# A change to a kernel

A Trainium2 kernel in Tile for eight cores. Each change is traced through the code before it is run; then its result is given, and at the end why.

## The inputs

From the reference program:

~~~python
D_MODEL = 1024
BATCH = 1
SEQ = 512
DEPTH = 1
D_CONV = D_MODEL // 2
CONV_W = 3
D_RWKV = D_MODEL // 2
HEAD_SIZE = 64
N_HEADS = D_RWKV // HEAD_SIZE
DECAY_LORA = 64
ICLR_LORA = 64
GATE_LORA = 128
GN_EPS = 64e-5
D_FF = 2816
RMS_EPS = 1e-6
COLS_A = 3 * D_CONV
COLS_B = 3 * D_RWKV + DECAY_LORA + ICLR_LORA + GATE_LORA
COLS_G = 2 * D_MODEL
COLS_IN = COLS_A + COLS_B + COLS_G
SPLIT_B = [D_RWKV, 2 * D_RWKV, 3 * D_RWKV, 3 * D_RWKV + DECAY_LORA, 3 * D_RWKV + DECAY_LORA + ICLR_LORA]
kernel_name = "hybrid_shortconv_rwkv7_macaron"
_first_inputs = setup_float32
_narrow_inputs = setup_float32
~~~

## The kernel

This version passes the check below. Parts that the changes do not touch are left out, as marked.

~~~python
import numpy as np
import ml_dtypes
import concourse.bass as bass
from concourse import mybir
F32 = mybir.dt.float32
BF = mybir.dt.bfloat16
I32 = mybir.dt.int32
ACT = mybir.ActivationFunctionType
ALU = mybir.AluOpType
C8 = ("core_a", "core_b", "hbm")
GROUPS = [list(range(8))]
T = 512
HW = 256
PW = HW + 4
NH = 2
CC = float(0.5 * np.exp(-0.5) * 64)
ECC = float(np.exp(CC))
EMC = float(np.exp(-CC))
LSC = float(0.5 * np.exp(-0.5))
def input_shard_spec():
    col = (None, None, C8)
# ... lines 22 to 34 left out
    same = lambda b: (s // b) == (t // b)
# ... lines 36 to 46 left out
def kernel(tc, ins, outs):
    nc = tc.nc
    out = outs[0]
    V, S, P, G, SP = nc.vector, nc.scalar, nc.tensor, nc.gpsimd, nc.sync
    cdram = nc.inline_tensor(consts(), name="cmats")
    with tc.sbuf_pool(name="w", bufs=1) as wp, \
# ... lines 53 to 68 stand in the diff
        wlo = sb([128, 64], BF, "wlo")
        wgu = sb([128, 64], BF, "wgu")
        xown = sb([128, 4, 128], BF, "xown")
        part = {h: sb([128, 8, HW], BF, f"part{h}") for h in range(NH)}
        xin = {h: part[h][:].rearrange("p (a b) f -> p a (b f)", a=2) for h in range(NH)}
        snd = {(s, h): sb([128, PW if s in "1xf" else HW], BF, f"snd{s}{h}") for s in "1ymxf" for h in range(NH)}
        rcv = {(s, h): sb([128, 8, PW if s in "1x" else HW], BF, f"rcv{s}{h}") for s in "1ymx" for h in range(NH)}
        for h in range(NH):
# ... lines 77 to 126 stand in the diff
        onf = sb([128, 128], F32, "onf")
        V.memset(onf[:], 1.0)
        idf = sb([128, 128], F32, "idf")
        V.tensor_copy(idf[:], ident)
        wrm = sb([1, 1], F32, "wrm")
# ... lines 132 to 138 stand in the diff
        V.tensor_scalar(pd[:, 7:8], pf[:, 16:17], -1.0, None, ALU.mult)
        V.tensor_scalar(pd[:, 8:9], pf[:, 16:17], -1.0, 1.0, ALU.mult, ALU.add)
        V.memset(pd[:, 9:10], CC)
        V.memset(pd[:, 10:11], -CC)
        rkm = sb([64, 64], BF, "rkm")
        V.tensor_scalar(rkm[:], ones[0:64, :], pf[0:64, 19:20], None, ALU.mult)
# ... lines 145 to 148 left out
        nsem = 2 * NH + 5 * NH
        with tc.collective(replica_groups=GROUPS, shared_outs=shared_outs, sems=nsem) as cc:
            sems = list(cc.sems)
            def rs_(s, h):
                sem = sems.pop()
                inc = cc.remote_dma_broadcast_einops(a2a[s, h], part[h][:], remote_sem=sem,
# ... lines 155 to 161 stand in the diff
            def ag_(s, h):
                sem = sems.pop()
                inc = cc.remote_dma_broadcast_einops(rcv[s, h][:], snd[s, h][:], remote_sem=sem,
                                                     repeat="R p f -> S p R f")
# ... lines 166 to 171 left out
            def rsqrt(xs, name):
                n, w = xs.shape
                it = tp.tile([n, w], I32, name="rq_i")
                V.tensor_scalar(it[:], xs.bitcast(I32), 1, None, ALU.logical_shift_right)
                y = tp.tile([n, w], I32, name="rq_s")
                V.tensor_scalar(y[:], it[:], -1, 0x5F3759DF, ALU.mult, ALU.add)
                hx = tp.tile([n, w], F32, name="rq_h")
                V.tensor_scalar(hx[:], xs, -0.5, None, ALU.mult)
                y = y[:].bitcast(F32)
                for i in range(2):
                    t = tp.tile([n, w], F32, name="rq_t")
                    V.tensor_tensor(t[:], y, y, ALU.mult)
                    V.tensor_tensor(t[:], t[:], hx[:], ALU.mult)
                    y2 = wp.tile([n, w], F32, name=name) if i == 1 else tp.tile([n, w], F32, name="rq_y")
                    V.scalar_tensor_tensor(y2[:], t[:], 1.5, y, ALU.add, ALU.mult)
# ... lines 187 to 210 stand in the diff
                    S.activation(th[0:mw], gs[0:mw, 0, :], ACT.Tanh, scale=0.5)
                    gu = tp.tile([128, HW], F32, name="gu2")
                    V.tensor_tensor(gu[0:mw], gs[0:mw, 0, :], gs[0:mw, 1, :], ALU.mult)
                    V.scalar_tensor_tensor(hb[0:mw, m, :], th[0:mw], 1.0, gu[0:mw], ALU.add, ALU.mult)
                for j2 in range(4):
                    ps = pa.tile([128, 2, HW], F32, name="gu")
# ... lines 217 to 223 stand in the diff
                rs_(s, h)
            def send_x(s, h, xf, gcol):
                t = snd[s, h]
# ... lines 227 to 233 stand in the diff
                V.tensor_tensor(t[:, HW + 2:PW], ps[:, 0:2], t[:, HW:HW + 2], ALU.subtract)
                ag_(s, h)
            def recv_tok(s, h):
                ss = tp.tile([128, 2], F32, name="ssum")
                V.tensor_reduce(ss[:], rcv[s, h][:, :, HW:PW].rearrange("p r (b a) -> p a r b", b=2),
                                mybir.AxisListType.XY, ALU.add)
                se = tp.tile([128, 2], F32, name="sse")
                V.tensor_scalar(se[:], ss[:], 1.0 / 1024, 1e-6, ALU.mult, ALU.add)
                return rsqrt(se[:], f"rt{h}")
            def recv_rs(s, h):
# ... lines 244 to 249 stand in the diff
                for a in range(2):
                    sqx = tp.tile([128, 1024], BF, name="of")
                    S.activation(sqx[:], xin[h][:, a, :], ACT.Square, accum_out=ssx[:, a:a + 1])
                sex = tp.tile([128, 2], F32, name="sse")
                V.tensor_scalar(sex[:], ssx[:], 1.0 / 1024, 1e-6, ALU.mult, ALU.add)
                for k2 in range(4):
                    pst = pb.tile([128, 2, HW], BF, name="sm")
                    for i in range(2):
                        for a in range(2):
                            k = 2 * k2 + i
                            P.transpose(pst[:, i, a * 128:(a + 1) * 128], xin[h][:, a, k * 128:(k + 1) * 128], ident)
                    for i in range(2):
# ... lines 262 to 288 stand in the diff
                    V.tensor_tensor(pbuf[j][:, o:o + HW], ps[:, 0, :], rs[:], ALU.mult)
                return rs
            def gate_stage(h, rs):
                for j in (5, 6):
                    ps = pa.tile([128, 2, HW], F32, name="gu")
                    for k in range(8):
                        P.matmul(ps[:, 0, :], lhsT=win[:, k, j, :], rhs=rcv["1", h][:, k, 0:HW], start=(k == 0), stop=(k == 7))
                    gs = tp.tile([128, HW], F32, name="gg")
                    V.tensor_tensor(gs[:], ps[:, 0, :], rs[:], ALU.mult)
                    gt = sb([128, HW], F32, f"gt{j}{h}")
                    S.activation(gt[:], gs[:], ACT.Tanh, scale=0.5)
                    gates[j, h] = gt
# ... lines 301 to 504 stand in the diff
                    ba = tp.tile([128, 2], F32, name="ba")
                    V.bn_aggr(ba[:], bs[:])
                    V.tensor_scalar(gve[:, a:a + 1], ba[:, 1:2], 64e-5, None, ALU.add)
                    ygn.append((yps, ba))
                rstd = rsqrt(gve[:], "rstd")
                for a in range(2):
                    V.tensor_scalar(ytok[:, a, :], ygn[a][0][:, 0:64], ygn[a][1][:, 0:1], rstd[:, a:a + 1], ALU.subtract, ALU.mult)
                pst = pb.tile([128, 512], BF, name="sm")
                for a in range(2):
                    P.transpose(pst[0:64, a * 128:(a + 1) * 128], ytok[:, a, :], ident)
                yy = tb(64, "yy", F32)
                V.tensor_tensor(yy[:], pst[0:64, 0:HW], A1[:], ALU.mult)
# ... lines 517 to 524 stand in the diff
                m1 = tp.tile([128, HW], F32, name="m1")
                V.scalar_tensor_tensor(m1[:], gates[5, h][:], 1.0, ya[:, 0:HW], ALU.add, ALU.mult)
                m2 = tp.tile([128, HW], F32, name="m2")
                V.scalar_tensor_tensor(m2[:], gates[6, h][:], 1.0, yb[:, 0:HW], ALU.add, ALU.mult)
                V.tensor_tensor(snd["m", h][:], m1[:], m2[:], ALU.add)
                ag_("m", h)
                ps = pa.tile([128, 2, HW], F32, name="gu")
                for k in range(8):
                    P.matmul(ps[:, 0, :], lhsT=wo[:, k, :], rhs=rcv["m", h][:, k, :], start=(k == 0), stop=(k == 7))
# ... lines 534 to 548 stand in the diff
                rs = recv_rs("x", h)
                ffn("ffn2", 2, h, lambda k, h=h: rcv["x", h][:, k, 0:HW], rs)
            for h in range(NH):
                hs = slice(h * HW, (h + 1) * HW)
                V.scalar_tensor_tensor(x3[:, hs], rs_sum(2, h), 0.25, x2[:, hs], ALU.mult, ALU.add)
                send_x("f", h, x3[:, hs], pf[:, 25:26])
            for h in range(NH):
                rsf = recv_tok("f", h)
                for a in range(2):
                    cs = slice(a * 128, (a + 1) * 128)
                    pst = pb.tile([128, 1024], BF, name="sm")
                    for k in range(8):
                        P.transpose(pst[:, k * 128:(k + 1) * 128], rcv["f", h][:, k, cs], ident)
                    of = tp.tile([128, 1024], BF, name="of")
# ... lines 563 to 566 left out
~~~

## The check

Each version is built for the chip and then run in the instruction-level simulator with its race detector on. The run must end, and the outputs must be finite and agree with the reference within bounds. A version can fail by a data race, a semaphore race, a deadlock, NaN or inf, wrong values, a read of memory that it has not written, or a refusal by the build. The simulator fills memory that was never written with NaN and refuses most reads of bytes that still belong to an earlier tile. Tile gives a tile its slot at its first write; tiles of one tag take their slots in the order in which the code first writes them, while other ready work may be reordered; a deadlock over slots is found when the kernel is built. The race detector takes semaphore waits and drains, with what follows from them, as order. Queue order serves between TensorE's matmuls and transposes, except in the row-tile case below; on another engine it does not order a compute instruction's write after an earlier compute instruction's read, whatever the distance. It also counts as data races, when nothing orders them, two engines on one PSUM bank and 32-partition quadrant, reads included; two matmuls from different row tiles of one tiling mode into one bank and quadrant; and two Pool instructions in which different Q7 cores both read or both write the same 16 partitions, the cores being counted from each operand's start partition. A wait on an engine's compute instruction covers its earlier compute instructions. Most reads of SBUF or PSUM bytes last written under another tensor's name are refused, padding included.

## Change 1, to the kernel above

~~~diff
--- before.py
+++ after.py
@@ -53,16 +53,17 @@
          tc.sbuf_pool(name="tmp", bufs=2) as tp, \
          tc.sbuf_pool(name="wk", bufs=1) as kp_, \
          tc.psum_pool(name="pa", bufs=3) as pa, \
-         tc.psum_pool(name="pb", bufs=4) as pb:
+         tc.psum_pool(name="pb", bufs=4) as pb, \
+         tc.psum_pool(name="px", bufs=1) as px:
         def sb(shape, dt, name):
             return wp.tile(shape, dt, name=name)
         xg1 = sb([128, 8, T], BF, "xg1")
         cm = sb([128, 9, 128], BF, "cm")
         prm = sb([128, 32], BF, "prm")
         pf = sb([128, 32], F32, "pf")
-        W = {}
-        for f in ("ffn1", "ffn2"):
-            W[f] = (sb([128, 8, 352], BF, f + "g"), sb([128, 8, 352], BF, f + "u"), sb([128, 3, 1024], BF, f + "d"))
+        wg = sb([128, 8, 352], BF, "wg")
+        wu = sb([128, 8, 352], BF, "wu")
+        wd = sb([128, 3, 1024], BF, "wd")
         win = sb([128, 8, 7, 128], BF, "win")
         wab = sb([128, 8, 128], BF, "wab")
         wo = sb([128, 8, 128], BF, "wo")
@@ -77,50 +78,61 @@
             rcv["f", h] = rcv["1", h]
         a2a = {(s, h): rcv[k, h][:] for s, k in ((1, "y"), (2, "m")) for h in range(NH)}
         pid = SP.partition_id()
-        SP.dma_start(out=cm[:], in_=cdram[:])
-        for h in range(NH):
-            SP.dma_start(out=xin[h],
-                         in_=ins["x"][0, h * HW:(h + 1) * HW, :].rearrange("(a p) d -> p a d", p=128))
-            if h == 0:
-                SP.dma_start(out=prm[:, 0:8], in_=ins["ffn1_norm"][0].rearrange("(k p) -> p k", p=128))
-                for (t_, n) in ((W["ffn1"][0], "ffn1_w_gate"), (W["ffn1"][1], "ffn1_w_up")):
-                    SP.dma_start(out=t_[:], in_=ins[n][0].rearrange("(k p) c -> p k c", p=128))
+        def col(ap):
+            return ap.rearrange("(p o) -> p o", o=1)
+        def load_x(h):
+            SP.dma_start(out=xin[h], in_=ins["x"][0, h * HW:(h + 1) * HW, :].rearrange("(a p) d -> p a d", p=128))
+        def load_gu(f, k0, k1):
+            for (t_, n) in ((wg, "_w_gate"), (wu, "_w_up")):
+                SP.dma_start(out=t_[:, k0:k1, :],
+                             in_=ins[f + n][0, k0 * 128:k1 * 128, :].rearrange("(k p) c -> p k c", p=128))
         def load_down(f):
-            d = W[f][2]
-            SP.dma_start(out=d[:, 0:2, :], in_=ins[f + "_w_down"][0, 0:256, :].rearrange("(k p) c -> p k c", p=128))
-            SP.dma_start(out=d[0:96, 2, :], in_=ins[f + "_w_down"][0, 256:352, :])
+            SP.dma_start(out=wd[:, 0:2, :], in_=ins[f + "_w_down"][0, 0:256, :].rearrange("(k p) c -> p k c", p=128))
+            SP.dma_start(out=wd[0:96, 2, :], in_=ins[f + "_w_down"][0, 256:352, :])
+        V.memset(prm[:, 8:32], 0.0)
+        mub = ins["mu_b"][0]
+        smalls = [lambda j=j: SP.dma_start(out=prm[0:64, 8 + j:9 + j], in_=col(mub[bass.ds(pid * 64 + 512 * j, 64)]))
+                  for j in range(3)]
+        smalls.append(lambda: SP.dma_start(out=prm[:, 11:13], in_=mub[1536:1792].rearrange("(k p) -> p k", p=128)))
+        for j, n in enumerate(("w0", "a0", "k_k", "k_a", "ln_x_w", "ln_x_b")):
+            smalls.append(lambda j=j, n=n: SP.dma_start(out=prm[0:64, 13 + j:14 + j], in_=col(ins[n][0])))
+        smalls.append(lambda: SP.dma_start(out=prm[0:64, 19:20], in_=col(ins["r_k"][0, 0])))
+        smalls.append(lambda: SP.dma_start(out=prm[64:128, 20:23], in_=ins["conv_w"][0].rearrange("w c -> c w")))
+        smalls.append(lambda: SP.dma_start(out=prm[:, 24:25], in_=col(ins["ffn2_norm"][0])))
+        smalls.append(lambda: SP.dma_start(out=prm[:, 25:26], in_=col(ins["final_norm"])))
+        smalls.append(lambda: SP.dma_start(out=wlo[0:64, :], in_=ins["w_decay_up"][0]))
+        smalls.append(lambda: SP.dma_start(out=wlo[64:128, :], in_=ins["w_iclr_up"][0]))
+        smalls.append(lambda: SP.dma_start(out=wgu[:], in_=ins["w_gate_up"][0]))
+        def sm_(n):
+            for _ in range(n):
+                if smalls:
+                    smalls.pop(0)()
+        SP.dma_start(out=cm[:, 0, :], in_=cdram[:, 0, :])
+        load_x(0)
+        SP.dma_start(out=prm[:, 0:8], in_=ins["ffn1_norm"][0].rearrange("(k p) -> p k", p=128))
+        for (t_, n) in ((wg, "_w_gate"), (wu, "_w_up")):
+            for k0 in (0, 4):
+                SP.dma_start(out=t_[:, k0:k0 + 4, :],
+                             in_=ins["ffn1" + n][0, k0 * 128:k0 * 128 + 512, :].rearrange("(k p) c -> p k c", p=128))
+        load_x(1)
         load_down("ffn1")
         SP.dma_start(out=xown[:], in_=ins["x"][0, :, bass.ds(pid * 128, 128)].rearrange("(a p) d -> p a d", p=128))
-        V.memset(prm[:, 8:32], 0.0)
+        SP.dma_start(out=prm[:, 23:24], in_=col(ins["mix_norm"][0]))
         win_s = ins["w_in"][0].rearrange("(k p) c -> p k c", p=128)
-        for j in range(3):
+        SP.dma_start(out=win[:, :, 3:5, :].rearrange("p k a b -> p k (a b)"), in_=win_s[:, :, 3072:3328])
+        sm_(2)
+        for j in (1, 0, 2):
             SP.dma_start(out=win[:, :, j, 0:64], in_=win_s[:, :, bass.ds(pid * 64 + 1536 + 512 * j, 64)])
+            sm_(2)
             SP.dma_start(out=win[:, :, j, 64:128], in_=win_s[:, :, bass.ds(pid * 64 + 512 * j, 64)])
-        SP.dma_start(out=win[:, :, 3:5, :].rearrange("p k a b -> p k (a b)"), in_=win_s[:, :, 3072:3328])
+            sm_(2)
+        sm_(8)
+        SP.dma_start(out=cm[:, 1:9, :], in_=cdram[:, 1:9, :])
         for j in range(2):
             SP.dma_start(out=win[:, :, 5 + j, :], in_=win_s[:, :, bass.ds(pid * 128 + 3328 + 1024 * j, 128)])
-        def col(ap):
-            return ap.rearrange("(p o) -> p o", o=1)
-        mub = ins["mu_b"][0]
-        for j in range(3):
-            SP.dma_start(out=prm[0:64, 8 + j:9 + j], in_=col(mub[bass.ds(pid * 64 + 512 * j, 64)]))
-        SP.dma_start(out=prm[:, 11:13], in_=mub[1536:1792].rearrange("(k p) -> p k", p=128))
-        for j, n in enumerate(("w0", "a0", "k_k", "k_a", "ln_x_w", "ln_x_b")):
-            SP.dma_start(out=prm[0:64, 13 + j:14 + j], in_=col(ins[n][0]))
-        SP.dma_start(out=prm[0:64, 19:20], in_=col(ins["r_k"][0, 0]))
-        SP.dma_start(out=prm[64:128, 20:23], in_=ins["conv_w"][0].rearrange("w c -> c w"))
-        SP.dma_start(out=prm[:, 23:24], in_=col(ins["mix_norm"][0]))
-        SP.dma_start(out=prm[:, 24:25], in_=col(ins["ffn2_norm"][0]))
-        SP.dma_start(out=prm[:, 25:26], in_=col(ins["final_norm"]))
-        SP.dma_start(out=wlo[0:64, :], in_=ins["w_decay_up"][0])
-        SP.dma_start(out=wlo[64:128, :], in_=ins["w_iclr_up"][0])
-        SP.dma_start(out=wgu[:], in_=ins["w_gate_up"][0])
         SP.dma_start(out=wab[0:64], in_=ins["w_out_b"][0].rearrange("(r p) c -> p r c", p=64))
         SP.dma_start(out=wab[64:128], in_=ins["w_out_a"][0].rearrange("(r p) c -> p r c", p=64))
         SP.dma_start(out=wo[:], in_=ins["w_o"][0].rearrange("(k p) c -> p k c", p=128))
-        for (t_, n) in ((W["ffn2"][0], "ffn2_w_gate"), (W["ffn2"][1], "ffn2_w_up")):
-            SP.dma_start(out=t_[:], in_=ins[n][0].rearrange("(k p) c -> p k c", p=128))
-        load_down("ffn2")
         ident = cm[:, 0, :]
         ones = sb([128, 64], BF, "ones")
         V.memset(ones[:], 1.0)
@@ -132,7 +144,9 @@
         V.memset(wrm[:], 0.0)
         S.activation(wrm[:], wrm[:], ACT.Exp)
         V.tensor_copy(pf[:, 0:8], prm[:, 0:8])
-        V.tensor_copy(pf[:, 8:26], prm[:, 8:26])
+        V.tensor_copy(pf[:, 23:24], prm[:, 23:24])
+        V.tensor_copy(pf[:, 8:23], prm[:, 8:23])
+        V.tensor_copy(pf[:, 24:26], prm[:, 24:26])
         pd = sb([128, 16], F32, "pd")
         V.tensor_scalar(pd[:, 0:5], pf[:, 8:13], -1.0, 1.0, ALU.mult, ALU.add)
         V.tensor_scalar(pd[:, 5:7], pf[:, 13:15], 0.5, None, ALU.mult)
@@ -155,7 +169,7 @@
                                                      rearrange="R p S f -> S p R f")
                 cc.wait_inc(sem, inc, acquire=[a2a[s, h]], acquire_for_writing=[part[h][:]])
             def rs_sum(s, h):
-                ps = pb.tile([128, 512], F32, name="sm")
+                ps = px.tile([128, 512], F32, name="xx")
                 for r in range(8):
                     P.matmul(ps[:, 0:HW], lhsT=ident, rhs=a2a[s, h][:, r, :], start=(r == 0), stop=(r == 7))
                 return ps[:, 0:HW]
@@ -187,24 +201,37 @@
                     y = y2[:]
                 return y
             def spread(rs, n, name):
-                ps = pb.tile([128, 512], F32, name="sm")
+                ps = px.tile([128, 512], F32, name="xx")
                 for a in range(2):
                     bc = tp.tile([128, 128], F32, name="bc")
                     S.activation(bc[:, 0:n], onf[:, 0:n], ACT.Copy, scale=rs[:, a:a + 1])
                     P.matmul(ps[0:n, a * 128:(a + 1) * 128], lhsT=bc[:, 0:n], rhs=idf[:], start=True, stop=True)
+                if name is None:
+                    return ps[0:n, 0:HW]
                 o = wp.tile([n, HW], F32, name=name)
                 S.copy(o[:], ps[0:n, 0:HW])
                 return o
-            def ffn(f, s, h, xgf, rs):
-                wg, wu, wd = W[f]
+            def ffn(f, s, h, xgf, rs, khalf=False):
                 hb = sb([128, 3, HW], BF, f"hb{h}")
+                pss = [pa.tile([128, 2, HW], F32, name="gu") for _ in range(3)]
+                mws = (128, 128, 96)
+                ks = [range(0, 4), range(4, 8)] if khalf else [range(8)]
+                def mm(m, i, kr):
+                    w = (wg, wu)[i]
+                    for k in kr:
+                        P.matmul(pss[m][0:mws[m], i, :], lhsT=w[:, k, m * 128:m * 128 + mws[m]], rhs=xgf(k),
+                                 start=(k == 0), stop=(k == 7))
+                if khalf:
+                    for i in range(2):
+                        for kr in ks:
+                            for m in range(3):
+                                mm(m, i, kr)
                 for m in range(3):
-                    mw = 128 if m < 2 else 96
-                    ps = pa.tile([128, 2, HW], F32, name="gu")
-                    for i, w in enumerate((wg, wu)):
-                        for k in range(8):
-                            P.matmul(ps[0:mw, i, :], lhsT=w[:, k, m * 128:m * 128 + mw], rhs=xgf(k),
-                                     start=(k == 0), stop=(k == 7))
+                    mw = mws[m]
+                    ps = pss[m]
+                    if not khalf:
+                        for i in range(2):
+                            mm(m, i, range(8))
                     gs = tp.tile([128, 2, HW], F32, name="gs")
                     V.tensor_tensor(gs[0:mw], ps[0:mw], rs[0:mw].unsqueeze(1).broadcast_to([mw, 2, HW]), ALU.mult)
                     th = tp.tile([128, HW], F32, name="th")
@@ -217,7 +244,7 @@
                     for i in range(2):
                         j = 2 * j2 + i
                         for m in range(3):
-                            mw = 128 if m < 2 else 96
+                            mw = mws[m]
                             P.matmul(ps[:, i, :], lhsT=wd[0:mw, m, j * 128:(j + 1) * 128], rhs=hb[0:mw, m, :],
                                      start=(m == 0), stop=(m == 2))
                     ev(j2, part[h][:, 2 * j2:2 * j2 + 2, :], ps[:])
@@ -227,7 +254,7 @@
                 V.tensor_scalar(t[:, 0:HW], xf, gcol, None, ALU.mult)
                 sq = tp.tile([128, HW], BF, name="sq")
                 S.activation(sq[:], xf, ACT.Square)
-                ps = pb.tile([128, 512], F32, name="sm")
+                ps = px.tile([128, 512], F32, name="xx")
                 for a in range(2):
                     P.matmul(ps[:, a:a + 1], lhsT=sq[:, a * 128:(a + 1) * 128], rhs=ones[:, 0:1], start=True, stop=True)
                 V.tensor_copy(t[:, HW:HW + 2], ps[:, 0:2])
@@ -244,6 +271,14 @@
                 return spread(recv_tok(s, h), 128, f"rs{h}")
             x0 = sb([128, T], F32, "x0")
             x1 = x2 = x3 = x0
+            def post1(h):
+                hs = slice(h * HW, (h + 1) * HW)
+                pst = px.tile([128, 512], BF, name="xx")
+                for a in range(2):
+                    P.transpose(pst[:, a * 128:(a + 1) * 128], xown[:, 2 * h + a, :], ident)
+                V.tensor_copy(x0[:, hs], pst[:, 0:HW])
+                V.scalar_tensor_tensor(x1[:, hs], rs_sum(1, h), 0.25, x0[:, hs], ALU.mult, ALU.add)
+                send_x("1", h, x1[:, hs], pf[:, 23:24])
             rs1 = []
             for h in range(NH):
                 ssx = tp.tile([128, 2], F32, name="ssx")
@@ -262,27 +297,23 @@
                         k = 2 * k2 + i
                         V.tensor_scalar(xg1[:, k, h * HW:(h + 1) * HW], pst[:, i, :], pf[:, k:k + 1], None, ALU.mult)
                 rs1.append(spread(rsqrt(sex[:], f"rt{h}"), 128, f"rs{h}"))
-                ffn("ffn1", 1, h, lambda k, h=h: xg1[:, k, h * HW:(h + 1) * HW], rs1[h])
-                if h == 0:
-                    pst = pb.tile([128, 512], BF, name="sm")
-                    for a in range(4):
-                        P.transpose(pst[:, a * 128:(a + 1) * 128], xown[:, a, :], ident)
-                    V.tensor_copy(x0[:], pst[:])
+                ffn("ffn1", 1, h, lambda k, h=h: xg1[:, k, h * HW:(h + 1) * HW], rs1[h], khalf=(h == 0))
+                post1(h)
             pbuf = [sb([128, 2 + T], BF, f"pbuf{j}") for j in range(5)]
             cubuf = sb([128, 2 + T], BF, "cubuf")
             for t_ in pbuf + [cubuf]:
                 V.memset(t_[:, 0:2], 0.0)
-            st = {"S": None}
+            st = {}
             zst = sb([64, 64], BF, "zst")
             V.memset(zst[:], 0.0)
-            qtz = [sb([64, 384], BF, f"qtz{a}") for a in range(2)]
-            for t_ in qtz:
-                V.memset(t_[:], 0.0)
+            st["S"] = zst
+            qtz = sb([64, 2, 384], BF, "qtz")
+            V.memset(qtz[:], 0.0)
             gates = {}
             def w_in_stage(h):
                 rs = recv_rs("1", h)
                 o = 2 + h * HW
-                for j in (1, 0, 2, 3, 4):
+                for j in (3, 1, 0, 2, 4):
                     ps = pa.tile([128, 2, HW], F32, name="gu")
                     for k in range(8):
                         P.matmul(ps[:, 0, :], lhsT=win[:, k, j, :], rhs=rcv["1", h][:, k, 0:HW], start=(k == 0), stop=(k == 7))
@@ -301,204 +332,237 @@
             def conv_stage(h):
                 o = 2 + h * HW
                 u = slice(64, 128)
-                V.tensor_tensor(cubuf[u, o:o + HW], pbuf[1][u, o:o + HW], pbuf[2][u, o:o + HW], ALU.mult)
+                G.tensor_tensor(cubuf[u, o:o + HW], pbuf[1][u, o:o + HW], pbuf[2][u, o:o + HW], ALU.mult)
                 a = tp.tile([128, HW], F32, name="cva")
-                V.tensor_scalar(a[u], cubuf[u, o:o + HW], pf[u, 22:23], None, ALU.mult)
+                G.tensor_scalar(a[u], cubuf[u, o:o + HW], pf[u, 22:23], None, ALU.mult)
                 V.scalar_tensor_tensor(a[u], cubuf[u, o - 1:o - 1 + HW], pf[u, 21:22], a[u], ALU.mult, ALU.add)
                 V.scalar_tensor_tensor(a[u], cubuf[u, o - 2:o - 2 + HW], pf[u, 20:21], a[u], ALU.mult, ALU.add)
-                V.tensor_tensor(snd["y", h][u, :], a[u], pbuf[0][u, o:o + HW], ALU.mult)
+                G.tensor_tensor(snd["y", h][u, :], a[u], pbuf[0][u, o:o + HW], ALU.mult)
             def kt_(shape, dt, name):
                 return kp_.tile(shape, dt, name=name)
-            def mix(j, n, h, name):
+            def tb(n, name, dt=BF, w=HW):
+                return kp_.tile([n, w], dt, name=name)
+            def mix(j, n, h, name, eng=None):
                 o = 2 + h * HW
                 d = tp.tile([128, HW], BF, name="mixd")
-                V.tensor_scalar(d[0:n], pbuf[j][0:n, o - 1:o - 1 + HW], pf[0:n, 8 + j:9 + j], None, ALU.mult)
-                m = kt_([128, HW], BF, name)
+                (eng or V).tensor_scalar(d[0:n], pbuf[j][0:n, o - 1:o - 1 + HW], pf[0:n, 8 + j:9 + j], None, ALU.mult)
+                m = kt_([128, HW], BF, f"{name}{h}")
                 V.scalar_tensor_tensor(m[0:n], pbuf[j][0:n, o:o + HW], pd[0:n, j:j + 1], d[0:n], ALU.mult, ALU.add)
                 return m
-            def tb(n, name, dt=BF, w=HW):
-                return kp_.tile([n, w], dt, name=name)
+            id64 = cm[0:64, 0, 0:64]
             def wkv(h):
                 L = slice(0, 64)
-                k_ = mix(1, 64, h, "mk")
-                r_ = mix(0, 64, h, "mr")
-                v_ = mix(2, 64, h, "mv")
                 lo = mix(3, 128, h, "ml")
-                gg = mix(4, 128, h, "mg")
                 th = tb(64, "thw")
                 S.activation(th[:], lo[0:64], ACT.Tanh)
                 zps = pb.tile([128, 512], F32, name="sm")
                 P.matmul(zps[0:64, 0:HW], lhsT=wlo[0:64, :], rhs=th[:], start=True, stop=True)
-                aps = pb.tile([128, 512], F32, name="sm")
-                P.matmul(aps[0:64, 0:HW], lhsT=wlo[64:128, :], rhs=lo[64:128], start=True, stop=True)
+                P.matmul(zps[0:64, HW:512], lhsT=wlo[64:128, :], rhs=lo[64:128], start=True, stop=True)
                 zt = tb(64, "zt", F32)
                 S.activation(zt[:], zps[0:64, 0:HW], ACT.Tanh, bias=pd[0:64, 5:6], scale=0.5)
                 at = tb(64, "at")
-                S.activation(at[:], aps[0:64, 0:HW], ACT.Tanh, bias=pd[0:64, 6:7], scale=0.5)
+                S.activation(at[:], zps[0:64, HW:512], ACT.Tanh, bias=pd[0:64, 6:7], scale=0.5)
                 lw = tb(64, "lw", F32)
                 V.tensor_scalar(lw[:], zt[:], -LSC, -LSC, ALU.mult, ALU.add)
                 Lc = tb(64, "Lc", F32)
                 V.tensor_tensor_scan(Lc[:], smask[:], lw[:], 0.0, ALU.mult, ALU.add)
-                Db = kt_([64, 4, 65], F32, "Db")
-                V.memset(Db[:, :, 0:1], ECC)
-                S.activation(Db[:, :, 1:65], Lc[:].rearrange("p (c t) -> p c t", t=64), ACT.Exp, bias=pd[0:64, 9:10])
-                Di = tb(64, "Di", F32)
-                S.activation(Di[:], Lc[:], ACT.Exp, bias=pd[0:64, 10:11], scale=-1.0)
-                dcs = kt_([64, 4], F32, "dcs")
-                V.tensor_scalar(dcs[:], Db[:, :, 64], EMC, None, ALU.mult)
-                kkr = tb(64, "kkr")
-                V.tensor_scalar(kkr[:], k_[L], pf[L, 15:16], None, ALU.mult)
+                k_ = mix(1, 64, h, "mk")
                 ksq = tb(64, "ksq")
-                V.tensor_tensor(ksq[:], kkr[:], kkr[:], ALU.mult)
-                nps = pb.tile([128, 512], F32, name="sm")
+                S.activation(ksq[:], k_[L], ACT.Square, scale=pf[L, 15:16])
+                nps = px.tile([128, 512], F32, name="xx")
                 for a in range(2):
                     P.matmul(nps[:, a:a + 1], lhsT=ksq[:, a * 128:(a + 1) * 128], rhs=ones[0:64, 0:1], start=True, stop=True)
                 kse = tp.tile([128, 2], F32, name="sse")
                 V.tensor_scalar(kse[:], nps[:, 0:2], 1e-24, None, ALU.max)
-                rn = spread(rsqrt(kse[:], "rnt"), 64, "rn")
+                kkr = tb(64, "kkr")
+                V.tensor_scalar(kkr[:], k_[L], pf[L, 15:16], None, ALU.mult)
+                rn = spread(rsqrt(kse[:], "rnt"), 64, None)
+                Db = kt_([64, 4, 66], BF, f"Db{h}")
+                V.memset(Db[:, :, 1:2], ECC)
+                S.activation(Db[:, :, 2:66], Lc[:].rearrange("p (c t) -> p c t", t=64), ACT.Exp, bias=pd[0:64, 9:10])
+                Di = tb(64, "Di")
+                S.activation(Di[:], Lc[:], ACT.Exp, bias=pd[0:64, 10:11], scale=-1.0)
+                dcs = kt_([64, 4], F32, f"dcs{h}")
+                V.tensor_scalar(dcs[:], Db[:, :, 65], EMC, None, ALU.mult)
                 kk = tb(64, "kk")
-                V.tensor_tensor(kk[:], kkr[:], rn[:], ALU.mult)
+                V.tensor_tensor(kk[:], kkr[:], rn, ALU.mult)
                 icn = tb(64, "icn")
                 V.tensor_scalar(icn[:], at[:], -0.5, -0.5, ALU.mult, ALU.add)
+                idn = tb(64, "idn")
+                V.tensor_tensor(idn[:], icn[:], Di[:], ALU.mult)
+                bn = kt_([64, HW], BF, f"bn{h}")
+                V.tensor_tensor(bn[:], kk[:], idn[:], ALU.mult)
+                AR = kt_([64, 2, 2, 128], BF, f"AR{h}")
+                pc = lambda ap: ap.rearrange("p a (c t) -> p a c t", t=64)
+                pc2 = lambda ap: ap.rearrange("p (a c t) -> p a c t", a=2, t=64)
+                D4 = Db[:].rearrange("p (a c) t -> p a c t", a=2)
+                V.tensor_tensor(pc(AR[:, :, 0, :]), pc2(kk[:]), D4[:, :, :, 1:65], ALU.mult)
+                r_ = mix(0, 64, h, "mr")
+                V.tensor_tensor(pc(AR[:, :, 1, :]), pc2(r_[L]), D4[:, :, :, 2:66], ALU.mult)
                 kf = tb(64, "kf")
                 V.tensor_scalar(kf[:], icn[:], pd[L, 7:8], pd[L, 8:9], ALU.mult, ALU.add)
-                kp = tb(64, "kp")
+                kp = kt_([64, HW], BF, f"kp{h}")
                 V.tensor_tensor(kp[:], k_[L], kf[:], ALU.mult)
-                bt = tb(64, "bt")
-                V.tensor_tensor(bt[:], kk[:], icn[:], ALU.mult)
-                AR = kt_([64, 2, 2, 128], BF, "AR")
-                c4 = lambda ap: ap.rearrange("p (a c t) -> p a c t", a=2, t=64)
-                D4 = Db[:].rearrange("p (a c) t -> p a c t", a=2)
-                for a in range(2):
-                    cs = slice(a * 128, (a + 1) * 128)
-                    sp = lambda ap: ap[:, cs].rearrange("p (c t) -> p c t", t=64)
-                    V.tensor_tensor(AR[:, a, 0, :].rearrange("p (c t) -> p c t", t=64), sp(kk), Db[:, 2 * a:2 * a + 2, 0:64], ALU.mult)
-                    V.tensor_tensor(AR[:, a, 1, :].rearrange("p (c t) -> p c t", t=64), sp(r_[L]), Db[:, 2 * a:2 * a + 2, 1:65], ALU.mult)
-                bn = kt_([64, HW], BF, "bn")
-                V.tensor_tensor(bn[:], bt[:], Di[:], ALU.mult)
-                kt = kt_([64, HW], BF, "kt")
+                kt = kt_([64, HW], BF, f"kt{h}")
                 V.tensor_tensor(kt[:], kp[:], Di[:], ALU.mult)
-                rk = tb(64, "rk")
-                V.tensor_tensor(rk[:], r_[L], kp[:], ALU.mult)
-                bps = pb.tile([128, 512], F32, name="sm")
-                P.matmul(bps[0:64, 0:HW], lhsT=rkm[:], rhs=rk[:], start=True, stop=True)
-                gt = tb(128, "gth")
-                S.activation(gt[:], gg[:], ACT.Tanh, scale=0.5)
-                sg = tb(128, "sg")
-                V.tensor_scalar(sg[:], gt[:], 0.5, 0.5, ALU.mult, ALU.add)
-                gps = pb.tile([128, 512], F32, name="sm")
-                P.matmul(gps[0:64, 0:HW], lhsT=wgu[:], rhs=sg[:], start=True, stop=True)
-                bv = tb(64, "bv", F32)
-                V.tensor_tensor(bv[:], bps[0:64, 0:HW], v_[L], ALU.mult)
-                A1 = kt_([64, HW], F32, "A1")
-                V.tensor_scalar(A1[:], gps[0:64, 0:HW], pf[L, 17:18], None, ALU.mult)
-                B1 = kt_([64, HW], F32, "B1")
-                V.scalar_tensor_tensor(B1[:], bv[:], pf[L, 18:19], gps[0:64, 0:HW], ALU.add, ALU.mult)
-                pairs = []
-                for a in range(2):
-                    cs = slice(a * 128, (a + 1) * 128)
+                v_ = mix(2, 64, h, "mv")
+                cs = [slice(a * 128, (a + 1) * 128) for a in range(2)]
+                scs, NMs, ESs = [], [], []
+                for a in range(2):
                     sc = pb.tile([128, 4, 128], F32, name="sm")
-                    P.matmul(sc[:, 0:2, :], lhsT=bn[:, cs], rhs=AR[:, a], start=True, stop=True)
-                    P.matmul(sc[:, 2:4, :], lhsT=kt[:, cs], rhs=AR[:, a], start=True, stop=True)
                     nn = pb.tile([128, 512], F32, name="sm")
-                    P.matmul(nn[:, 0:128], lhsT=AR[:, a, 0, :], rhs=bn[:, cs], start=True, stop=True)
-                    NM = kt_([128, 5, 128], BF, f"NM{a}")
-                    V.tensor_tensor(NM[:, 1:5, :], sc[:, 0:1, :].broadcast_to([128, 4, 128]), cm[:, 4:8, :], ALU.mult)
+                    P.matmul(nn[:, 0:128], lhsT=AR[:, a, 0, :], rhs=bn[:, cs[a]], start=True, stop=True)
+                    P.matmul(sc[:, 0:2, :], lhsT=bn[:, cs[a]], rhs=AR[:, a], start=True, stop=True)
+                    P.matmul(sc[:, 2:4, :], lhsT=kt[:, cs[a]], rhs=AR[:, a], start=True, stop=True)
+                    NM = kt_([128, 2, 128], BF, f"NM{a}{h}")
                     V.tensor_tensor(NM[:, 0, :], nn[:, 0:128], cm[:, 8, :], ALU.mult)
-                    A3 = kt_([128, 3, 128], BF, f"A3{a}")
-                    V.tensor_tensor(A3[:], sc[:, 1:4, :], cm[:, 1:4, :], ALU.mult)
-                    tps = pb.tile([128, 4, 64], BF, name="sm")
-                    P.transpose(tps[:, 0, :], AR[:, a, 0, :], cm[0:64, 0, 0:64])
-                    P.transpose(tps[:, 1, :], bn[:, cs], cm[0:64, 0, 0:64])
-                    P.transpose(tps[:, 2, :], kt[:, cs], cm[0:64, 0, 0:64])
-                    P.transpose(tps[:, 3, :], v_[L, cs], cm[0:64, 0, 0:64])
-                    tok = kt_([128, 5, 64], BF, f"tok{a}")
-                    S.copy(tok[:, 0, :], tps[:, 0, :])
-                    S.copy(tok[:, 2:5, :], tps[:, 1:4, :])
-                    pairs.append((NM, A3, tok))
-                inv = []
-                for a in range(2):
-                    NM, A3, tok = pairs[a]
-                    q1 = kt_([128, 2, 2, 128], BF, f"q1{a}")
+                    V.tensor_tensor(NM[:, 1, :], sc[:, 0, :], cm[:, 4, :], ALU.mult)
+                    ES = kt_([128, 4, 128], BF, f"ES{a}{h}")
+                    S.copy(ES[:], sc[:])
+                    NMs.append(NM)
+                    ESs.append(ES)
+                q1s = []
+                for a in range(2):
+                    NM = NMs[a]
                     ps = pb.tile([128, 2, 128], F32, name="sm")
                     P.matmul(ps[:, 0], lhsT=NM[:, 1, :], rhs=NM[:, 0, :], start=True, stop=True)
                     P.matmul(ps[:, 1], lhsT=NM[:, 0, :], rhs=NM[:, 1, :], start=True, stop=True)
-                    V.tensor_tensor(q1[:, :, 1, :], NM[:, 0:2, :], cm[:, 0:1, :].broadcast_to([128, 2, 128]), ALU.add)
+                    q1 = kt_([128, 2, 2, 128], BF, f"q1{a}")
+                    V.tensor_tensor(q1[:, :, 1, :], NM[:], cm[:, 0:1, :].broadcast_to([128, 2, 128]), ALU.add)
                     S.copy(q1[:, :, 0, :], ps[:])
+                    q1s.append(q1)
+                q2s = []
+                for a in range(2):
+                    q1 = q1s[a]
                     ps = pb.tile([128, 2, 2, 128], F32, name="sm")
                     P.matmul(ps[:, 0], lhsT=q1[:, 1, 0, :], rhs=q1[:, 0], start=True, stop=True)
                     P.matmul(ps[:, 1], lhsT=q1[:, 0, 0, :], rhs=q1[:, 1], start=True, stop=True)
                     q2 = kt_([128, 2, 2, 128], BF, f"q2{a}")
                     S.copy(q2[:, :, 0, :], ps[:, :, 0, :])
                     V.tensor_tensor(q2[:, :, 1, :], ps[:, :, 1, :], q1[:, :, 1, :], ALU.add)
+                    q2s.append(q2)
+                NOs, A3s = [], []
+                for a in range(2):
+                    NO = kt_([128, 3, 128], BF, f"NO{a}{h}")
+                    G.tensor_tensor(NO[:], ESs[a][:, 0:1, :].broadcast_to([128, 3, 128]), cm[:, 5:8, :], ALU.mult)
+                    NOs.append(NO)
+                tts = []
+                for a in range(2):
+                    q2 = q2s[a]
                     ps = pb.tile([128, 2, 128], F32, name="sm")
                     P.matmul(ps[:, 0], lhsT=q2[:, 1, 0, :], rhs=q2[:, 0, 1, :], start=True, stop=True)
-                    P.matmul(ps[:, 1], lhsT=q2[:, 0, 0, :], rhs=q2[:, 1, 1, :], start=True, stop=True)
+                    P.matmul(ps[:, 1], lhsT=ident, rhs=q2[:, 1, 1, :], start=True, stop=False)
+                    P.matmul(ps[:, 1], lhsT=q2[:, 0, 0, :], rhs=q2[:, 1, 1, :], start=False, stop=True)
                     tt = kt_([128, 2, 128], BF, f"t3{a}")
-                    V.tensor_tensor(tt[:], ps[:], q2[:, :, 1, :], ALU.add)
-                    for j in range(3):
+                    V.tensor_tensor(tt[:, 0, :], ps[:, 0], q2[:, 0, 1, :], ALU.add)
+                    S.copy(tt[:, 1, :], ps[:, 1])
+                    tts.append(tt)
+                for j in range(3):
+                    y1s = []
+                    for a in range(2):
                         ps = pb.tile([128, 512], F32, name="sm")
-                        P.matmul(ps[:, 0:128], lhsT=NM[:, 2 + j, :], rhs=tt[:, 0, :], start=True, stop=True)
+                        P.matmul(ps[:, 0:128], lhsT=NOs[a][:, j, :], rhs=tts[a][:, 0, :], start=True, stop=True)
                         y1 = kt_([128, 128], BF, f"y1{a}")
-                        S.copy(y1[:], ps[:, 0:128])
+                        if a == 0:
+                            S.copy(y1[:], ps[:, 0:128])
+                        else:
+                            V.tensor_copy(y1[:], ps[:, 0:128])
+                        y1s.append(y1)
+                    for a in range(2):
+                        tt, y1 = tts[a], y1s[a]
                         ps = pb.tile([128, 2, 128], F32, name="sm")
+                        P.matmul(ps[:, 1], lhsT=ident, rhs=tt[:, 1, :], start=True, stop=False)
+                        P.matmul(ps[:, 1], lhsT=y1[:], rhs=tt[:, 1, :], start=False, stop=True)
                         if j < 2:
                             P.matmul(ps[:, 0], lhsT=tt[:, 1, :], rhs=y1[:], start=True, stop=True)
-                        P.matmul(ps[:, 1], lhsT=y1[:], rhs=tt[:, 1, :], start=True, stop=True)
                         t2 = kt_([128, 2, 128], BF, f"tn{a}{j % 2}")
                         if j < 2:
-                            V.tensor_tensor(t2[:], ps[:], tt[:], ALU.add)
+                            V.tensor_tensor(t2[:, 0, :], ps[:, 0], tt[:, 0, :], ALU.add)
+                        if j == 2 and a == 1:
+                            V.tensor_copy(t2[:, 1, :], ps[:, 1])
                         else:
-                            V.tensor_tensor(t2[:, 1, :], ps[:, 1], tt[:, 1, :], ALU.add)
-                        tt = t2
-                    inv.append(tt)
+                            S.copy(t2[:, 1, :], ps[:, 1])
+                        tts[a] = t2
+                    if j == 0:
+                        for a in range(2):
+                            A3 = kt_([128, 3, 128], BF, f"A3{a}{h}")
+                            G.tensor_tensor(A3[:], ESs[a][:, 1:4, :], cm[:, 1:4, :], ALU.mult)
+                            A3s.append(A3)
+                        tps = pa.tile([128, 2, 4, 64], BF, name="gu")
+                        for a in range(2):
+                            P.transpose(tps[:, a, 0, :], AR[:, a, 0, :], id64)
+                            P.transpose(tps[:, a, 1, :], bn[:, cs[a]], id64)
+                            P.transpose(tps[:, a, 2, :], kt[:, cs[a]], id64)
+                            P.transpose(tps[:, a, 3, :], v_[L, cs[a]], id64)
+                        tok = kt_([128, 2, 5, 64], BF, f"tok{h}")
+                        S.copy(tok[:, :, 0, :], tps[:, :, 0, :])
+                        S.copy(tok[:, :, 2:5, :], tps[:, :, 1:4, :])
+                        aps = pa.tile([128, 2, HW], F32, name="gu")
+                        for a in range(2):
+                            P.matmul(aps[:, a, 0:64], lhsT=A3s[a][:, 1, :], rhs=tok[:, a, 4, :], start=True, stop=True)
+                        S.copy(tok[:, :, 1, :], aps[:, :, 0:64])
+                        rk = tb(64, "rk")
+                        V.tensor_tensor(rk[:], r_[L], kp[:], ALU.mult)
+                        gg = mix(4, 128, h, "mg")
+                        gt = tb(128, "gth")
+                        S.activation(gt[:], gg[:], ACT.Tanh, scale=0.5)
+                        sg = tb(128, "sg")
+                        V.tensor_scalar(sg[:], gt[:], 0.5, 0.5, ALU.mult, ALU.add)
+                        bg = pa.tile([128, 2, HW], F32, name="gu")
+                        P.matmul(bg[0:64, 0, :], lhsT=rkm[:], rhs=rk[:], start=True, stop=True)
+                        P.matmul(bg[0:64, 1, :], lhsT=wgu[:], rhs=sg[:], start=True, stop=True)
+                        bv = tb(64, "bv", F32)
+                        V.tensor_tensor(bv[:], bg[0:64, 0, :], v_[L], ALU.mult)
+                        A1 = kt_([64, HW], F32, f"A1{h}")
+                        V.tensor_scalar(A1[:], bg[0:64, 1, :], pf[L, 17:18], None, ALU.mult)
+                        B1 = kt_([64, HW], F32, f"B1{h}")
+                        V.scalar_tensor_tensor(B1[:], bv[:], pf[L, 18:19], bg[0:64, 1, :], ALU.add, ALU.mult)
+                wxp = [pb.tile([128, 512], F32, name="sm") for _ in range(2)]
+                wx = kt_([128, 2, 2, 64], BF, f"wx{h}")
+                for a in range(2):
+                    P.matmul(wxp[a][:, 0:128], lhsT=tts[a][:, 1, :], rhs=tok[:, a, 0:2, :], start=True, stop=True)
+                    o = wx[:, a].rearrange("p a b -> p (a b)")
+                    if a == 0:
+                        V.tensor_copy(o, wxp[a][:, 0:128])
+                    else:
+                        S.copy(o, wxp[a][:, 0:128])
+                gps = pb.tile([128, 4, 128], F32, name="sm")
+                gi = kt_([64, 4, 64], BF, f"gi{h}")
+                for ci in range(4):
+                    a, c = divmod(ci, 2)
+                    rows = slice(c * 64, c * 64 + 64)
+                    P.matmul(gps[0:64, ci, 0:64], lhsT=wx[rows, a, 0, :], rhs=tok[rows, a, 2, :], start=True, stop=True)
+                    if c == 1:
+                        V.tensor_tensor(gi[:, 2 * a:2 * a + 2, :], gps[0:64, 2 * a:2 * a + 2, 0:64],
+                                        id64.unsqueeze(1).broadcast_to([64, 2, 64]), ALU.add)
+                qps = pb.tile([128, 512], F32, name="sm")
+                for a in range(2):
+                    P.matmul(qps[0:64, cs[a]], lhsT=wx[:, a, 0, :], rhs=A3s[a][:, 0, :], start=True, stop=True)
+                qt = qtz
+                V.tensor_tensor(qt[:].rearrange("p a (c t) -> p a c t", t=192)[:, :, :, 0:64],
+                                pc2(qps[0:64, 0:HW]), pc(AR[:, :, 1, :]), ALU.add)
+                Sc = []
+                for ci in range(4):
+                    a, c = divmod(ci, 2)
+                    rows = slice(c * 64, c * 64 + 64)
+                    S0 = st["S"]
+                    Sc.append(S0)
+                    sps = pb.tile([128, 512], F32, name="sm")
+                    P.matmul(sps[0:64, 0:64], lhsT=tok[rows, a, 2, :], rhs=wx[rows, a, 1, :], start=True, stop=False)
+                    P.matmul(sps[0:64, 0:64], lhsT=tok[rows, a, 3, :], rhs=tok[rows, a, 4, :], start=False, stop=False)
+                    P.matmul(sps[0:64, 0:64], lhsT=gi[:, ci, :], rhs=S0[:], start=False, stop=True)
+                    S1 = sb([64, 64], BF, f"S{h}{ci}")
+                    S.activation(S1[:], sps[0:64, 0:64], ACT.Copy, scale=dcs[:, ci:ci + 1])
+                    st["S"] = S1
                 ytok = kt_([128, 2, 64], BF, "ytok")
                 gve = tp.tile([128, 2], F32, name="gve")
                 ygn = []
                 for a in range(2):
-                    NM, A3, tok = pairs[a]
-                    TT = inv[a][:, 1, :]
-                    ps = pb.tile([128, 512], F32, name="sm")
-                    P.matmul(ps[:, 0:64], lhsT=A3[:, 1, :], rhs=tok[:, 4, :], start=True, stop=True)
-                    S.copy(tok[:, 1, :], ps[:, 0:64])
-                    ps = pb.tile([128, 512], F32, name="sm")
-                    P.matmul(ps[:, 0:128], lhsT=TT, rhs=tok[:, 0:2, :], start=True, stop=True)
-                    wx = kt_([128, 2, 64], BF, f"wx{a}")
-                    V.tensor_copy(wx[:], ps[:, 0:128].rearrange("p (a b) -> p a b", a=2))
-                    ps = pb.tile([128, 512], F32, name="sm")
-                    P.matmul(ps[0:64, 0:128], lhsT=wx[:, 0, :], rhs=A3[:, 0, :], start=True, stop=True)
-                    qt = qtz[a]
-                    V.tensor_tensor(qt[:].rearrange("p (c t) -> p c t", t=192)[:, :, 0:64],
-                                    ps[0:64, 0:128].rearrange("p (c t) -> p c t", t=64),
-                                    AR[:, a, 1, :].rearrange("p (c t) -> p c t", t=64), ALU.add)
                     yps = pb.tile([128, 512], F32, name="sm")
-                    Sc = []
+                    P.matmul(yps[:, 0:64], lhsT=A3s[a][:, 0, :], rhs=wx[:, a, 1, :], start=True, stop=False)
+                    P.matmul(yps[:, 0:64], lhsT=A3s[a][:, 2, :], rhs=tok[:, a, 4, :], start=False, stop=False)
                     for c in range(2):
-                        ci = 2 * a + c
-                        rows = slice(c * 64, c * 64 + 64)
-                        gp = pb.tile([128, 512], F32, name="sm")
-                        P.matmul(gp[0:64, 0:64], lhsT=wx[rows, 0, :], rhs=tok[rows, 2, :], start=True, stop=True)
-                        hp = pb.tile([128, 512], F32, name="sm")
-                        P.matmul(hp[0:64, 0:64], lhsT=tok[rows, 2, :], rhs=wx[rows, 1, :], start=True, stop=False)
-                        P.matmul(hp[0:64, 0:64], lhsT=tok[rows, 3, :], rhs=tok[rows, 4, :], start=False, stop=True)
-                        gi = kt_([64, 64], BF, f"gi{ci}")
-                        V.tensor_tensor(gi[:], gp[0:64, 0:64], cm[0:64, 0, 0:64], ALU.add)
-                        hd = kt_([64, 64], F32, f"hd{ci}")
-                        V.tensor_scalar(hd[:], hp[0:64, 0:64], dcs[:, ci:ci + 1], None, ALU.mult)
-                        S0 = st["S"]
-                        Sc.append(S0)
-                        S1 = kt_([64, 64], BF, f"S{h}{ci}")
-                        if S0 is None:
-                            V.tensor_copy(S1[:], hd[:])
-                        else:
-                            sps = pb.tile([128, 512], F32, name="sm")
-                            P.matmul(sps[0:64, 0:64], lhsT=gi[:], rhs=S0[:], start=True, stop=True)
-                            V.scalar_tensor_tensor(S1[:], sps[0:64, 0:64], dcs[:, ci:ci + 1], hd[:], ALU.mult, ALU.add)
-                        st["S"] = S1
-                    P.matmul(yps[:, 0:64], lhsT=A3[:, 0, :], rhs=wx[:, 1, :], start=True, stop=False)
-                    P.matmul(yps[:, 0:64], lhsT=A3[:, 2, :], rhs=tok[:, 4, :], start=False, stop=False)
-                    for c in range(2):
-                        P.matmul(yps[:, 0:64], lhsT=qt[:, c * 128:c * 128 + 128], rhs=(zst if Sc[c] is None else Sc[c])[:],
+                        P.matmul(yps[:, 0:64], lhsT=qt[:, a, c * 128:c * 128 + 128], rhs=Sc[2 * a + c][:],
                                  start=False, stop=(c == 1))
                     bs = tp.tile([128, 6], F32, name="bs")
                     V.bn_stats(bs[:], yps[:, 0:64])
@@ -517,8 +581,8 @@
                 V.tensor_tensor(snd["y", h][0:64, :], yy[:], B1[:], ALU.add)
                 ag_("y", h)
             def out_stage(h):
-                ya = pb.tile([128, 512], F32, name="sm")
-                yb = pb.tile([128, 512], F32, name="sm")
+                ya = pa.tile([128, 512], F32, name="gu")
+                yb = pa.tile([128, 512], F32, name="gu")
                 for r in range(8):
                     P.matmul(yb[:, 0:HW], lhsT=wab[0:64, r, :], rhs=rcv["y", h][0:64, r, :], start=(r == 0), stop=(r == 7))
                     P.matmul(ya[:, 0:HW], lhsT=wab[64:128, r, :], rhs=rcv["y", h][64:128, r, :], start=(r == 0), stop=(r == 7))
@@ -534,15 +598,17 @@
                 hs = slice(h * HW, (h + 1) * HW)
                 V.scalar_tensor_tensor(x2[:, hs], ps[:, 0, :], 0.5, x1[:, hs], ALU.mult, ALU.add)
                 send_x("x", h, x2[:, hs], pf[:, 24:25])
+            rss = []
             for h in range(NH):
-                hs = slice(h * HW, (h + 1) * HW)
-                V.scalar_tensor_tensor(x1[:, hs], rs_sum(1, h), 0.25, x0[:, hs], ALU.mult, ALU.add)
-                send_x("1", h, x1[:, hs], pf[:, 23:24])
-            for h in range(NH):
-                rs = w_in_stage(h)
+                rss.append(w_in_stage(h))
+                if h == 1:
+                    for t_ in (wg, wu, wd):
+                        G.tensor_copy(t_[0:1, 0, 0:1], snd["1", 1][0:1, 0:1])
+                    load_gu("ffn2", 0, 8)
+                    load_down("ffn2")
+                wkv(h)
                 conv_stage(h)
-                wkv(h)
-                gate_stage(h, rs)
+                gate_stage(h, rss[h])
             for h in range(NH):
                 out_stage(h)
             for h in range(NH):
~~~

### Trace

1. The diff in order, no judgement.
 - Pools: adds `px` with `bufs=1`, tag "xx". FFN weights become one set `wg`, `wu`, `wd`.
 - Loads are reordered on SP. `cm` comes in two parts, ffn2's weights are loaded later, and `pf` is copied in four ranges.
 - `rs_sum`, `spread` and `send_x` move from `pb` to `px`.
 - `ffn` takes three "gu" tiles up front and a `khalf` order.
 - `post1(h)` does the x0 transposes, `rs_sum(1, h)` and `send_x("1", h, ...)` inside the ffn1 loop.
 - State starts at `zst`, and `qtz` is one tile.
 - `conv_stage` moves three operations to Pool.
 - `wkv` is rewritten: `zps` holds two products, `gps` holds four, `sps` accumulates three products, and `NO` and `A3` run on Pool.
 - `out_stage` takes `ya`, `yb` from `pa`.
 - The main loop calls `wkv(h)` before `conv_stage(h)` and reloads the FFN weights at h = 1.

2. PSUM space. A "gu" tile is 2·256·4 = 2048 bytes, one bank; "sm" and "xx" are at most one bank. 3 + 4 + 1 = 8 banks, exactly what the core has.

3. Does one `px` slot block itself? In `post1`, `pst` is read by `V.tensor_copy` before `rs_sum` writes the next tile, and that tile is read by the `x1` line before `send_x` writes. In `wkv`, `nps` is last read by `kse`, then `spread(..., None)` takes the slot and `rn` is read by `kk`. No "xx" tile is written between those. No cycle.

4. `khalf`. For i = 0 the order is k 0..3 for m = 0,1,2, then k 4..7 for m = 0,1,2; then i = 1. In each bank, group i = 0 has ended before `start` of i = 1 clears that bank's bits, and the two use disjoint columns. Sums stay whole. All these contractions use 128 rows, so no row tiles arise.

5. Shared weights. `G.tensor_copy(t_[0:1, 0, 0:1], snd["1", 1][0:1, 0:1])` writes one element after the ffn1 reads; the reload then covers it. `wd[0:96, 2, :]` covers the rows the third chunk reads. Tracked accesses order all three. The element copied was written by `send_x("1", 1)`.

6. `Db` is [64, 4, 66]; column 0 is never written. Readers take `1:65`, `2:66` and column 65; column 1 has the memset and 2..65 have the Exp. Closed.

7. `zps` in `wkv(0)`. The lines are
 `P.matmul(zps[0:64, 0:HW], lhsT=wlo[0:64, :], rhs=th[:], start=True, stop=True)`
 `P.matmul(zps[0:64, HW:512], lhsT=wlo[64:128, :], rhs=lo[64:128], start=True, stop=True)`.
 Both have K = 64 and M = 64, hence one tiling mode. The first takes its operands from partitions 0..63, row tile 0; the second from 64..127, row tile 64. Outputs are columns 0..255 and 256..511 of one 2 KiB bank, partitions 0..63, quadrants 0 and 1. Previously the second wrote `aps`, its own bank.
 Does anything order the two? The second needs `wlo` and `lo`, both ready before `th`, which ScalarE derives from `lo`. It reads nothing that the first produces, and no reader of `zps` stands between them. Only queue order is left. The Trainium skill's PSUM page says that different row tiles may not access one bank at the same time, that software must synchronise them, and that two such TensorE writes into one bank and quadrant raise the collision error. The check grants queue order between TensorE instructions except in this case. Disjoint columns do not help, since the collision goes by bank and quadrant. The suspicion stands: a data race on the first trip.

8. `gps` repeats it. For ci = 0, `rows` is 0..63; for ci = 1, 64..127; both write `gps[0:64, ci, 0:64]` of one bank. The `gi` add comes only after c = 1, so no read separates ci = 0 from ci = 1. The removed code gave each c its own `gp` tile.

9. `sps` too: at ci = 1 the first two matmuls use rows 64..127, then `lhsT=gi[:, ci, :]` uses rows 0..63, accumulating on the same elements. Formerly `hp` and `sps` were separate tiles.

10. Order of `wkv` and `conv_stage`. `wkv(0)` ends with the write `snd["y", h][0:64, :]` and `ag_("y", h)`, which sends `snd[s, h][:]`, all 128 partitions. Rows 64..127 are written only by `G.tensor_tensor(snd["y", h][u, :], ...)` in `conv_stage`, now called after. In the code's order the send comes first, so at h = 0 it reads 64 rows that nothing shown has written. The later Pool write is held behind the send. A second certain fault, but it lies at the end of `wkv(0)`, after `zps`, `gps` and `sps`.

11. Pool cores. Conv operands start at partition 64, so cores 0..3 serve 64..127. `NO` and `A3` start at 0, so cores 4..7 serve those partitions. `A3` of h and `cubuf` of h share no tile, and no wait between them is visible. Whether this is a further race is left open.

12. Weighing. Steps 7, 8, 9 and 10 hold on every schedule; step 11 is left open. `zps` is the earliest: its matmuls are issued near the top of `wkv(0)`, while the send of unwritten rows depends on everything that follows from `zps`. The forecast is a data race, two row tiles writing one PSUM bank and quadrant, with the read of unwritten `snd["y", 0]` rows as the fault behind it.

Verdict before the run: it fails with a data race (chance of passing: 2 in 100).

### Result

The version failed with a data race.

~~~text
concourse.bass_interp.WorkerRaceCondition: Worker process crashed during simulation: 1 (exit code 1), 2 (exit code 1), 3 (exit code 1), 4 (exit code 1), 5 (exit code 1), 6 (exit code 1)
Worker 1 raised bass_rust.PsumBankConflict: PSUM bank conflict (core 0): PE WRITE(sm_702) and the earlier PE WRITE(sm_702) both use PSUM bank 3, partitions 0-31, and nothing orders them: the earlier instruction is PE instruction #488 and engine PE is only synchronized with PE instructions through #470. PSUM collision: two Tensor Engine matmuls from different row tiles (stationary operands at SBUF partitions 0 and 64, tiling mode 64x64) write the same PSUM bank quadrant (partitions 0-63 and 0-63) without ordering. The PE array runs different row tiles of one tiling mode concurrently; on trn2 th [cut]
Prior Instruction I-703 :  PE Matmult wait:S[Activation_88]>=27 out=[dt.float32@sm_702_set:[[512, 64], [1, 256]]] in=[dt.bfloat16@thw_700_set:[[256, 64], [1, 256]], dt.bfloat16@wlo_122_set:[[64, 64], [1, 64]]] start_tensor_calc=True stop_tensor_calc=True tile_size=(64, 64) tile_position=(0, 0) ldweights=False  layer=timed_kernel
Current Instruction I-704 :  PE Matmult out=[dt.float32@sm_702_set+256:[[512, 64], [1, 256]]] in=[dt.bfloat16@ml0_698_set+16384:[[256, 64], [1, 256]], dt.bfloat16@wlo_122_set+4096:[[64, 64], [1, 64]]] start_tensor_calc=True stop_tensor_calc=True tile_size=(64, 64) tile_position=(64, 0) ldweights=False  update:S[PE_88]+=2 layer=timed_kernel
Prior Instruction Traceback:
File "kernel.py", line 609, in kernel
wkv(h)
File "kernel.py", line 359, in wkv
P.matmul(zps[0:64, 0:HW], lhsT=wlo[0:64, :], rhs=th[:], start=True, stop=True)
~~~

## Trying a fix

Step 7 found it: I-703 and I-704 are the two `zps` products (tile `sm_702`, bank 3); I-703 is PE #488, with PE synchronised only through #470. This repair gives each row tile its own bank, for steps 8 and 9 too, cures step 10, and starts the Pool operands of step 11 at partition 0.

~~~diff
--- before.py
+++ after.py
@@ -333,10 +333,10 @@
                 o = 2 + h * HW
                 u = slice(64, 128)
-                G.tensor_tensor(cubuf[u, o:o + HW], pbuf[1][u, o:o + HW], pbuf[2][u, o:o + HW], ALU.mult)
+                G.tensor_tensor(cubuf[:, o:o + HW], pbuf[1][:, o:o + HW], pbuf[2][:, o:o + HW], ALU.mult)
                 a = tp.tile([128, HW], F32, name="cva")
-                G.tensor_scalar(a[u], cubuf[u, o:o + HW], pf[u, 22:23], None, ALU.mult)
+                G.tensor_scalar(a[:], cubuf[:, o:o + HW], pf[:, 22:23], None, ALU.mult)
                 V.scalar_tensor_tensor(a[u], cubuf[u, o - 1:o - 1 + HW], pf[u, 21:22], a[u], ALU.mult, ALU.add)
                 V.scalar_tensor_tensor(a[u], cubuf[u, o - 2:o - 2 + HW], pf[u, 20:21], a[u], ALU.mult, ALU.add)
-                G.tensor_tensor(snd["y", h][u, :], a[u], pbuf[0][u, o:o + HW], ALU.mult)
+                G.tensor_tensor(snd["y", h][:], a[:], pbuf[0][:, o:o + HW], ALU.mult)
             def kt_(shape, dt, name):
                 return kp_.tile(shape, dt, name=name)
@@ -358,9 +358,10 @@
                 zps = pb.tile([128, 512], F32, name="sm")
                 P.matmul(zps[0:64, 0:HW], lhsT=wlo[0:64, :], rhs=th[:], start=True, stop=True)
-                P.matmul(zps[0:64, HW:512], lhsT=wlo[64:128, :], rhs=lo[64:128], start=True, stop=True)
+                aps = pb.tile([128, 512], F32, name="sm")
+                P.matmul(aps[0:64, 0:HW], lhsT=wlo[64:128, :], rhs=lo[64:128], start=True, stop=True)
                 zt = tb(64, "zt", F32)
                 S.activation(zt[:], zps[0:64, 0:HW], ACT.Tanh, bias=pd[0:64, 5:6], scale=0.5)
                 at = tb(64, "at")
-                S.activation(at[:], zps[0:64, HW:512], ACT.Tanh, bias=pd[0:64, 6:7], scale=0.5)
+                S.activation(at[:], aps[0:64, 0:HW], ACT.Tanh, bias=pd[0:64, 6:7], scale=0.5)
                 lw = tb(64, "lw", F32)
                 V.tensor_scalar(lw[:], zt[:], -LSC, -LSC, ALU.mult, ALU.add)
@@ -527,13 +528,12 @@
                     else:
                         S.copy(o, wxp[a][:, 0:128])
-                gps = pb.tile([128, 4, 128], F32, name="sm")
                 gi = kt_([64, 4, 64], BF, f"gi{h}")
-                for ci in range(4):
-                    a, c = divmod(ci, 2)
+                for c in range(2):
                     rows = slice(c * 64, c * 64 + 64)
-                    P.matmul(gps[0:64, ci, 0:64], lhsT=wx[rows, a, 0, :], rhs=tok[rows, a, 2, :], start=True, stop=True)
-                    if c == 1:
-                        V.tensor_tensor(gi[:, 2 * a:2 * a + 2, :], gps[0:64, 2 * a:2 * a + 2, 0:64],
-                                        id64.unsqueeze(1).broadcast_to([64, 2, 64]), ALU.add)
+                    gps = pb.tile([128, 4, 128], F32, name="sm")
+                    for a in range(2):
+                        P.matmul(gps[0:64, a, 0:64], lhsT=wx[rows, a, 0, :], rhs=tok[rows, a, 2, :], start=True, stop=True)
+                    V.tensor_tensor(gi[:].rearrange("p (a c) n -> p a c n", c=2)[:, :, c, :], gps[0:64, 0:2, 0:64],
+                                    id64.unsqueeze(1).broadcast_to([64, 2, 64]), ALU.add)
                 qps = pb.tile([128, 512], F32, name="sm")
                 for a in range(2):
@@ -548,10 +548,17 @@
                     S0 = st["S"]
                     Sc.append(S0)
-                    sps = pb.tile([128, 512], F32, name="sm")
-                    P.matmul(sps[0:64, 0:64], lhsT=tok[rows, a, 2, :], rhs=wx[rows, a, 1, :], start=True, stop=False)
-                    P.matmul(sps[0:64, 0:64], lhsT=tok[rows, a, 3, :], rhs=tok[rows, a, 4, :], start=False, stop=False)
-                    P.matmul(sps[0:64, 0:64], lhsT=gi[:, ci, :], rhs=S0[:], start=False, stop=True)
+                    hp = pb.tile([128, 512], F32, name="sm")
+                    P.matmul(hp[0:64, 0:64], lhsT=tok[rows, a, 2, :], rhs=wx[rows, a, 1, :], start=True, stop=False)
+                    P.matmul(hp[0:64, 0:64], lhsT=tok[rows, a, 3, :], rhs=tok[rows, a, 4, :], start=False, stop=(c == 1))
                     S1 = sb([64, 64], BF, f"S{h}{ci}")
-                    S.activation(S1[:], sps[0:64, 0:64], ACT.Copy, scale=dcs[:, ci:ci + 1])
+                    if c == 0:
+                        P.matmul(hp[0:64, 0:64], lhsT=gi[:, ci, :], rhs=S0[:], start=False, stop=True)
+                        S.activation(S1[:], hp[0:64, 0:64], ACT.Copy, scale=dcs[:, ci:ci + 1])
+                    else:
+                        hd = kt_([64, 64], F32, f"hd{a}")
+                        V.tensor_scalar(hd[:], hp[0:64, 0:64], dcs[:, ci:ci + 1], None, ALU.mult)
+                        sps = pb.tile([128, 512], F32, name="sm")
+                        P.matmul(sps[0:64, 0:64], lhsT=gi[:, ci, :], rhs=S0[:], start=True, stop=True)
+                        V.scalar_tensor_tensor(S1[:], sps[0:64, 0:64], dcs[:, ci:ci + 1], hd[:], ALU.mult, ALU.add)
                     st["S"] = S1
                 ytok = kt_([128, 2, 64], BF, "ytok")
@@ -607,6 +614,6 @@
                     load_gu("ffn2", 0, 8)
                     load_down("ffn2")
+                conv_stage(h)
                 wkv(h)
-                conv_stage(h)
                 gate_stage(h, rss[h])
             for h in range(NH):
~~~

Each bank now sees one row tile between releases. `conv_stage` fills `snd["y", h]` before `ag_` sends it; its Pool operands start at partition 0 like `NO` and `A3`, and `wkv` then overwrites rows 0 to 63. Extra "sm" tiles are first written in an order that four slots can serve. The risks are bfloat16 `Db` and `ES` against the bounds, and faults in parts of `wkv` that the run never reached. Passing is somewhat more likely than not. Chance of passing: 64 in 100.

The patched version passed the check.

The run confirms the patch as a whole, in the simulator and not on a chip. It cures the fault: row tiles get separate banks in all three places. No hunk was tested alone, and nothing shows that widening the three Pool operations was needed. Given up are the shared `zps` bank, the single `gps` tile for all four products, the three-product sum at odd chunks and `wkv(h)` before `conv_stage(h)`; the write of `yy` plus `B1` now also waits for Pool.

## Why change 1 failed

The rule that decides is the check's: queue order serves between TensorE instructions, except across row tiles of one tiling mode in one bank and quadrant. Before the change, `aps`, the per-`c` `gp` and the pair `hp` and `sps` kept such products in separate tiles.

On a chip. The hazard is real on trn2: the Trainium skill's PSUM page gives measurements of two row tiles of one tiling mode writing one bank and quadrant. They raised the collision error (status 1004) from 4 fp32 columns up; each matmul here writes 256. That outcome is not run for this kernel.

The trace in hindsight. Step 7 decided it. One support in it is a guess: that `wlo` and `lo` are "both ready before `th`" stands on no printed line for `wlo`. It does not matter, since nothing but queue order places one instruction after the other.

The failing run stopped at `zps`, so steps 8, 9 and 10 were not run on their own. Steps 8 and 10 hold by the code. Step 9 names a real fault, but step 12 goes too far in saying that it holds on every schedule. At ci = 1 the third product reads the state that ScalarE makes from the `sps` tile of ci = 0, so it waits for the last product of ci = 0, and that wait covers all that TensorE issued before it. If the first two products of ci = 1 were issued ahead of that last product, they would be ordered; if they came after it, only queue order would be left. No printed line settles which happened. The patched version removes all three: `gps` is split by `c`, odd chunks sum through `hd`, and `conv_stage(h)` fills rows 64..127 of `snd["y", h]` before `ag_` sends them. Step 11 stays open for the failing version; the patched version starts those Pool operands at partition 0, so the cores line up.

To carry over. When a change packs matmuls into one PSUM bank to save tiles, check the start partitions of their operands: different row tiles of one tiling mode writing one bank and quadrant need an order, and queue order or disjoint columns do not supply it.
